# Buffer-reuse ordering in the pooled-branch evacuation of a hand-synchronised gated attention/pool layer

A Trainium2 kernel in raw Bass, reviewed for correctness before it was run.

## The reference

~~~python
import math
import jax, jax.numpy as jnp
from jax import lax
import numpy as np
D_MODEL = 2048
BATCH = 1
SEQ = 256
DEPTH = 1
HEAD_DIM = 128
N_HEAD_SLOTS = 8
DILATED_GROUPS = ((128, 1), (512, 4), (2048, 16))
N_GROUPS = len(DILATED_GROUPS)
ATTN_WIDTH = N_HEAD_SLOTS * HEAD_DIM
POOL_WINDOWS = (2, 4, 8, 16)
N_POOL_GROUPS = len(POOL_WINDOWS)
POOL_WIDTH = D_MODEL // 2
POOL_GROUP = POOL_WIDTH // N_POOL_GROUPS
N_BRANCHES = 2
SPLIT_SIZES = (N_GROUPS * ATTN_WIDTH,
               N_GROUPS * ATTN_WIDTH,
               N_GROUPS * ATTN_WIDTH,
               ATTN_WIDTH,
               POOL_WIDTH,
               POOL_WIDTH,
               N_BRANCHES * D_MODEL)
IN_WIDTH = sum(SPLIT_SIZES)
DEEPNORM_ALPHA = (2.0 * DEPTH) ** 0.25
DEEPNORM_BETA = (8.0 * DEPTH) ** -0.25
LN_EPS = 1e-5
NEG_INF = -1e30
kernel_name = "hybrid_dilated_attn_pool_gated_deepnorm"
def layer_norm(x, gamma, beta):
    xf = x.astype(jnp.float32)
    mu = jnp.mean(xf, axis=-1, keepdims=True)
    var = jnp.mean(jnp.square(xf - mu), axis=-1, keepdims=True)
    y = (xf - mu) * lax.rsqrt(var + LN_EPS) * gamma.astype(jnp.float32) + beta.astype(jnp.float32)
    return y.astype(x.dtype)
def dilated_window_attention(q, k, v, window, dilation):
    B, S, H, hd = q.shape
    steps = window // dilation
    span = steps * dilation
    Sp = -(-S // span) * span
    L = Sp // dilation
    nb = L // steps
    def to_blocks(t):
        t = jnp.pad(t, ((0, 0), (0, Sp - S), (0, 0), (0, 0)))
        t = t.reshape(B, L, dilation, H, hd).transpose(0, 2, 1, 3, 4)
        return t.reshape(B, dilation, nb, steps, H, hd)
    def with_prev(t):
        prev = jnp.pad(t[:, :, :-1], ((0, 0), (0, 0), (1, 0), (0, 0), (0, 0), (0, 0)))
        return jnp.concatenate([prev, t], axis=3)
    qb = to_blocks(q)
    kb = with_prev(to_blocks(k))
    vb = with_prev(to_blocks(v))
    scores = jnp.einsum('brnqhd,brnkhd->brnhqk', qb, kb,
                        preferred_element_type=jnp.float32) * (hd ** -0.5)
    qi = np.arange(steps)[:, None]
    kj = np.arange(2 * steps)[None, :]
    dist = steps + qi - kj
    blk = np.arange(nb)[:, None, None]
    mask = (dist >= 0) & (dist <= steps) & ((blk > 0) | (kj >= steps))[...]
    scores = jnp.where(jnp.asarray(mask)[None, None, :, None], scores, NEG_INF)
    m = jnp.max(scores, axis=-1, keepdims=True)
    e = jnp.exp(scores - m)
    den = jnp.sum(e, axis=-1)
    o = jnp.einsum('brnhqk,brnkhd->brnqhd', e.astype(v.dtype), vb,
                   preferred_element_type=jnp.float32)
    o = o / jnp.transpose(den, (0, 1, 2, 4, 3))[..., None]
    lse = m[..., 0] + jnp.log(den)
    o = o.reshape(B, dilation, L, H, hd).transpose(0, 2, 1, 3, 4).reshape(B, Sp, H, hd)[:, :S]
    lse = jnp.transpose(lse, (0, 1, 2, 4, 3)).reshape(B, dilation, L, H)
    lse = lse.transpose(0, 2, 1, 3).reshape(B, Sp, H)[:, :S]
    return o, lse
def causal_pool_mixer(u, w_pool, pool_scale):
    B, S, _ = u.shape
    uf = u.astype(jnp.float32)
    c = jnp.concatenate([jnp.zeros((B, 1, POOL_WIDTH), jnp.float32), jnp.cumsum(uf, axis=1)], axis=1)
    hi = np.arange(1, S + 1)
    outs = []
    for g, w in enumerate(POOL_WINDOWS):
        lo = np.maximum(hi - w, 0)
        cnt = np.minimum(hi, w).astype(np.float32)
        sl = slice(g * POOL_GROUP, (g + 1) * POOL_GROUP)
        window_sum = jnp.take(c[..., sl], hi, axis=1) - jnp.take(c[..., sl], lo, axis=1)
        outs.append(window_sum / jnp.asarray(cnt)[None, :, None] - uf[..., sl])
    p = jnp.stack(outs, axis=2).astype(u.dtype)
    y = jnp.einsum('bsgc,gcd->bsgd', p, w_pool).reshape(B, S, POOL_WIDTH)
    return y * pool_scale
def hybrid_layer(x, w_in, b_gate, w_pool, pool_scale, w_proj_attn, w_proj_pool, w_out, ln_gamma, ln_beta):
    B, S, _ = x.shape
    h = jnp.einsum('bsd,de->bse', x, w_in)
    idx = list(np.cumsum(SPLIT_SIZES)[:-1])
    q, k, v, z_attn, u_pool, z_pool, g_pre = jnp.split(h, idx, axis=-1)
    q = q.reshape(B, S, N_GROUPS, N_HEAD_SLOTS, HEAD_DIM)
    k = k.reshape(B, S, N_GROUPS, N_HEAD_SLOTS, HEAD_DIM)
    v = v.reshape(B, S, N_GROUPS, N_HEAD_SLOTS, HEAD_DIM)
    outs, lses = [], []
    for g, (window, dilation) in enumerate(DILATED_GROUPS):
        o_g, lse_g = dilated_window_attention(q[:, :, g], k[:, :, g], v[:, :, g], window, dilation)
        outs.append(o_g)
        lses.append(lse_g)
    wts = jax.nn.softmax(jnp.stack(lses, axis=0), axis=0)
    o = jnp.sum(wts[..., None] * jnp.stack(outs, axis=0), axis=0).reshape(B, S, ATTN_WIDTH)
    y_attn = o.astype(x.dtype) * jax.nn.silu(z_attn)
    y_pool = causal_pool_mixer(u_pool, w_pool, pool_scale) * jax.nn.silu(z_pool)
    gates = jax.nn.sigmoid((g_pre + b_gate).astype(jnp.float32)).astype(x.dtype)
    g_attn, g_pool = jnp.split(gates, 2, axis=-1)
    merged = g_attn * jnp.einsum('bsc,cd->bsd', y_attn, w_proj_attn) \
        + g_pool * jnp.einsum('bsc,cd->bsd', y_pool, w_proj_pool)
    out = jnp.einsum('bsd,de->bse', merged, w_out)
    return layer_norm(DEEPNORM_ALPHA * x + out, ln_gamma, ln_beta)
def setup_inputs(seed: int = 0) -> dict:
    key = jax.random.key(seed)
    ks = jax.random.split(key, 11)
    f32 = jnp.float32
    x = jax.random.normal(ks[0], (BATCH, SEQ, D_MODEL), f32)
    w_in = jax.random.normal(ks[1], (DEPTH, D_MODEL, IN_WIDTH), f32) * D_MODEL ** -0.5
    b_gate = jax.random.normal(ks[2], (DEPTH, N_BRANCHES * D_MODEL), f32) * 0.02
    w_pool = jax.random.normal(ks[3], (DEPTH, N_POOL_GROUPS, POOL_GROUP, POOL_GROUP), f32) * POOL_GROUP ** -0.5
    pool_scale = 1.0 + 0.02 * jax.random.normal(ks[4], (DEPTH, POOL_WIDTH), f32)
    w_proj_attn = jax.random.normal(ks[5], (DEPTH, ATTN_WIDTH, D_MODEL), f32) * ATTN_WIDTH ** -0.5 * DEEPNORM_BETA
    w_proj_pool = jax.random.normal(ks[6], (DEPTH, POOL_WIDTH, D_MODEL), f32) * POOL_WIDTH ** -0.5 * DEEPNORM_BETA
    w_out = jax.random.normal(ks[7], (DEPTH, D_MODEL, D_MODEL), f32) * D_MODEL ** -0.5 * DEEPNORM_BETA
    ln_gamma = 1.0 + 0.02 * jax.random.normal(ks[8], (DEPTH, D_MODEL), f32)
    ln_beta = 0.02 * jax.random.normal(ks[9], (DEPTH, D_MODEL), f32)
    return {"x": x, "w_in": w_in, "b_gate": b_gate, "w_pool": w_pool, "pool_scale": pool_scale,
            "w_proj_attn": w_proj_attn, "w_proj_pool": w_proj_pool, "w_out": w_out,
            "ln_gamma": ln_gamma, "ln_beta": ln_beta}
def reference(x, w_in, b_gate, w_pool, pool_scale, w_proj_attn, w_proj_pool, w_out, ln_gamma, ln_beta):
    for layer in range(DEPTH):
        x = hybrid_layer(x, w_in[layer], b_gate[layer], w_pool[layer], pool_scale[layer],
                         w_proj_attn[layer], w_proj_pool[layer], w_out[layer],
                         ln_gamma[layer], ln_beta[layer])
    return x
_drawn_inputs = setup_inputs
def setup_inputs(seed=0):
    import zlib
    import numpy as np
    out = dict(_drawn_inputs(seed))
    spreads = {}
    factors = {'b_gate': 8.0,
     'pool_scale': 8.0,
     'w_proj_attn': 3.109,
     'ln_gamma': 2.862,
     'ln_beta': 2.783}
    for name, (base, spread) in spreads.items():
        noise = np.random.default_rng([zlib.crc32(name.encode()), seed]).standard_normal(out[name].shape)
        drawn = base * np.exp(spread * noise) if base else spread * noise
        out[name] = __import__('jax').numpy.asarray(drawn.astype(out[name].dtype))
    for name, factor in factors.items():
        out[name] = (out[name] * factor).astype(out[name].dtype)
    return out
~~~

## The kernel before

This version failed with a data race:

~~~text
RaceCondition: Single-core race (core 0)
WRITE(yp_f_97) without proper synchronization with prior op READ(yp_f_97) which is DVE instruction #545, but this WRITE is only synchronized with DVE instructions through #544.
Prior Instruction I-3020 : DVE TensorTensor wait:S[yp_hi_done]>=1 out=[dt.float32r@yp_lo_94_set:[[2048, 128], [1, 512]]] in=[dt.float32@yp_f_97_set:[[1024, 128], [1, 512]], dt.float32@yp_hi_93_set:[[2048, 128], [1, 512]]] op=AluOpType.subtract  update:S[yp_split]++1
Current Instruction I-3025 : DVE TensorTensor wait:S[yp_hi_done]>=1 out=[dt.float32@yp_f_97_set:[[1024, 128], [1, 512]]] in=[dt.float32@attn_ps_set+1024:[[2048, 128], [1, 512]], dt.float32@szp_71_set+1024:[[2048, 128], [1, 512]]] op=AluOpType.mult  update:S[yp_f_ready]++1
~~~

~~~python
from contextlib import ExitStack
import numpy as np
import concourse.bass as bass
from concourse import mybir
F32 = mybir.dt.float32
F32R = mybir.dt.float32r
ALU = mybir.AluOpType
ACT = mybir.ActivationFunctionType
P = 128
SEQ = 256
D_MODEL = 2048
HEADS = 8
HEAD_DIM = 128
DILATED = ((128, 1), (512, 4), (2048, 16))
GROUPS = len(DILATED)
POOL_WINDOWS = (2, 4, 8, 16)
POOL_GROUP = 256
ATTN_WIDTH = HEADS * HEAD_DIM
POOL_WIDTH = D_MODEL // 2
POOL_TILES = POOL_WIDTH // P
POOL_STEPS = 4
LN_EPS = 1e-5
ALPHA = 2.0 ** 0.25
SCALE = HEAD_DIM ** -0.5
NEG_INF = -1e30
TT = SEQ // P
KT = D_MODEL // P
OT = D_MODEL // P
HALF = KT // 2
CHUNK = KT * P
RING = 3
AHEAD = 2
A_STEPS, A_CHUNKS = HEADS, 12
B_STEPS, B_CHUNKS = 4, 12
POOL_MAP = A_STEPS * A_CHUNKS
B_FIRST = POOL_MAP + 1
C_FIRST = B_FIRST + B_STEPS * B_CHUNKS
CHUNKS = C_FIRST + OT
C_LOOP = 4
Z_ATTN, V_FIRST, U_POOL, Z_POOL = 6, 7, 10, 11
SCORES_AFTER, PT_AFTER = 6, 8
A_EVACS = 8
B_EVACS = 8
S0 = GROUPS * P
S1 = GROUPS * SEQ
PTW = SEQ + P
PAD = 16
def layer_kernel(nc, xt_d, x_d, stream_d, bias_d, scale_d, gamma_d, beta_d, ident_d, mask_d,
                 coef_d, inv_d, out_d):
    with ExitStack() as ctx:
        def sem(name):
            return ctx.enter_context(nc.semaphore(name))
        def psum(name, shape):
            return ctx.enter_context(nc.psum_tensor(name, shape, F32))
        arena = ctx.enter_context(nc.sbuf_tensor("arena", [P, 206 * 256], F32))
        del arena
        base = nc.sbuf_base - 206 * 1024
        base = (base + 31) // 32 * 32
        def place(at, items):
            made = []
            for name, shape, dt in items:
                made.append(nc.alloc_sbuf_tensor_at(name, [P] + shape, dt, offset=at))
                at += 4 * int(np.prod(shape))
            return at, made
        at, (xt_hi, xt_lo, w_raw, w_hi, w_lo, ident, coef, gate_bias, neg_bias, pool_scale,
             nmax, smax, den, rden, stats, mv, rstd, shift) = place(base, [
                 ("xt_hi", [KT, SEQ], F32R), ("xt_lo", [KT, SEQ], F32R),
                 ("w_raw", [RING, CHUNK], F32), ("w_hi", [RING, CHUNK], F32R),
                 ("w_lo", [RING, CHUNK], F32R), ("ident", [P], F32),
                 ("coef", [POOL_TILES * POOL_STEPS], F32), ("gate_bias", [2 * OT], F32),
                 ("neg_bias", [2 * OT], F32), ("pool_scale", [POOL_TILES], F32),
                 ("nmax", [8], F32), ("smax", [8], F32), ("den", [8], F32), ("rden", [8], F32),
                 ("stats", [TT, OT, 6], F32), ("mv", [TT, 8], F32), ("rstd", [8], F32),
                 ("shift", [8], F32)])
        at_ya = at
        at, (ya_hi, ya_lo) = place(at_ya, [("ya_hi", [HEADS, SEQ], F32R),
                                           ("ya_lo", [HEADS, SEQ], F32R)])
        at_p = at
        at, (p_hi, p_lo) = place(at_p, [("p_hi", [POOL_TILES, SEQ], F32R),
                                        ("p_lo", [POOL_TILES, SEQ], F32R)])
        at, (szp, e_gate, recip_in, tmp, sum_f) = place(at, [
            ("szp", [POOL_TILES, SEQ], F32), ("e_gate", [2, SEQ], F32),
            ("recip_in", [SEQ], F32), ("tmp", [2, SEQ], F32), ("sum_f", [SEQ], F32)])
        at_phase = at
        end_a, (q_hi, q_lo, k_hi, k_lo, vt_f, v_hi, v_lo, mask, s_sb, pt_hi, pt_lo, silu_za,
                u_pad, pool_a, pool_b, inv) = place(at_phase, [
                    ("q_hi", [GROUPS, SEQ], F32R), ("q_lo", [GROUPS, SEQ], F32R),
                    ("k_hi", [GROUPS, SEQ], F32R), ("k_lo", [GROUPS, SEQ], F32R),
                    ("vt_f", [GROUPS, SEQ], F32), ("v_hi", [GROUPS, SEQ], F32R),
                    ("v_lo", [GROUPS, SEQ], F32R), ("mask", [S0 + S1], F32),
                    ("s_sb", [S0 + S1], F32), ("pt_hi", [GROUPS, PTW], F32R),
                    ("pt_lo", [GROUPS, PTW], F32R), ("silu_za", [SEQ], F32),
                    ("u_pad", [PAD + SEQ], F32), ("pool_a", [PAD + SEQ], F32),
                    ("pool_b", [PAD + SEQ], F32), ("inv", [POOL_TILES, SEQ], F32)])
        _, (xt_raw,) = place(at_phase, [("xt_raw", [KT, SEQ], F32)])
        end_b, (yp_hi, yp_lo, merged_hi, merged_lo, yp_f) = place(at_phase, [
            ("yp_hi", [POOL_TILES, SEQ], F32R), ("yp_lo", [POOL_TILES, SEQ], F32R),
            ("merged_hi", [OT, SEQ], F32R), ("merged_lo", [OT, SEQ], F32R),
            ("yp_f", [2, 2 * SEQ], F32)])
        _, (res,) = place(at_p, [("res", [TT, D_MODEL], F32)])
        _, (gamma, beta) = place(at_ya, [("gamma", [D_MODEL], F32), ("beta", [D_MODEL], F32)])
        _, (ot_f,) = place(at_phase, [("ot_f", [RING, SEQ], F32)])
        assert max(end_a, end_b) <= nc.sbuf_usable_end, (end_a, end_b, nc.sbuf_usable_end)
        proj_ps = psum("proj_ps", [P, 2, 512])
        attn_ps = psum("attn_ps", [P, 4 * 512])
        turn_ps = psum("turn_ps", [P, 512])
        mixed_ps = psum("mixed_ps", [P, 512])
        x_landed = [sem(f"x_landed{q}") for q in range(4)]
        consts_landed = sem("consts_landed")
        tail_landed = sem("tail_landed")
        raw_landed = [sem(f"raw_landed{s}") for s in range(RING)]
        x_hi_done = sem("x_hi_done")
        x_lo_done = sem("x_lo_done")
        hi_split = sem("hi_split")
        lo_split = sem("lo_split")
        chunk_done = sem("chunk_done")
        act_evac = sem("act_evac")
        proj_free = sem("proj_free")
        bias_ready = sem("bias_ready")
        pads_zero = sem("pads_zero")
        scores_ready = sem("scores_ready")
        max_ready = sem("max_ready")
        exp_done = sem("exp_done")
        probs_ready = sem("probs_ready")
        vt_ready = sem("vt_ready")
        v_hi_done = sem("v_hi_done")
        v_split = sem("v_split")
        pt_ready = sem("pt_ready")
        pt_hi_done = sem("pt_hi_done")
        pt_split = sem("pt_split")
        mixed_ready = sem("mixed_ready")
        mixed_free = sem("mixed_free")
        y_split = sem("y_split")
        pool_split = sem("pool_split")
        pool_ready = sem("pool_ready")
        yp_f_ready = sem("yp_f_ready")
        yp_hi_done = sem("yp_hi_done")
        yp_split = sem("yp_split")
        merged_split = sem("merged_split")
        turned = sem("turned")
        turn_free = sem("turn_free")
        vec = sem("vec")
        var_ready = sem("var_ready")
        std_ready = sem("std_ready")
        shift_ready = sem("shift_ready")
        norm_done = sem("norm_done")
        out_ready = sem("out_ready")
        out_landed = sem("out_landed")
        N_CONSTS = 6
        CONSTS = 16 * N_CONSTS
        block = ctx.enter_context(nc.Block())
        def landed(eng, n, j, i, per):
            eng.wait_ge(raw_landed[(n + j) % RING], 16 * ((n + j) // RING + 1) + i * (16 * per // RING))
        @block.sync
        def _(sp):
            def load(slot, chunk):
                sp.dma_start(w_raw[:, slot, :], stream_d[chunk, :, :]).then_inc(raw_landed[slot], 16)
            def load_x(q):
                sp.dma_start(xt_raw[:, 4 * q:4 * q + 4, :], xt_d[q, :, :, :]).then_inc(x_landed[q], 16)
            load_x(0)
            load(0, 0)
            for q in range(1, 4):
                load_x(q)
            load(1, 1)
            load(2, 2)
            whole = (CHUNKS - RING) // RING
            with sp.Fori(0, whole) as i:
                for j in range(RING):
                    sp.wait_ge(lo_split, i * (2 * RING) + 2 * (j + 1))
                    sp.dma_start(w_raw[:, j, :],
                                 stream_d[bass.ds(i * RING + (RING + j), 1), :, :]
                                 .rearrange("a p n -> (a p) n")).then_inc(raw_landed[j], 16)
            for n in range(RING * (whole + 1), CHUNKS):
                sp.wait_ge(lo_split, 2 * (n - RING + 1))
                load(n % RING, n)
        @block.tensor
        def _(pe):
            mm, turn = nc.tensor.matmul, nc.tensor.transpose
            def product(out, a_hi, a_lo, b_hi, b_lo, first=True, last=True):
                mm(out, a_hi, b_hi, start=first, stop=False)
                mm(out, a_hi, b_lo, start=False, stop=False)
                return mm(out, a_lo, b_hi, start=False, stop=last)
            def chunk(n, j, i, per, moving, between=None):
                slot = (n + j) % RING
                for half in range(2):
                    pe.wait_ge(lo_split, 2 * (n + j) + half + 1 + i * (2 * per))
                    for k in range(half * HALF, (half + 1) * HALF):
                        if between:
                            between(k)
                        out, hi, lo, first, last = moving(k)
                        cols = slice(k * P, (k + 1) * P)
                        done = product(out, w_hi[:, slot, cols], w_lo[:, slot, cols], hi, lo, first, last)
                done.then_inc(chunk_done, 1)
            def next_bank(n, j, i, per):
                pe.wait_ge(proj_free, n + j + i * per)
            def from_x(bank):
                return lambda k: (proj_ps[:, bank, 0:SEQ], xt_hi[:, k, :], xt_lo[:, k, :],
                                  k == 0, k == KT - 1)
            def x_arrives(k):
                if k % 4 == 0:
                    pe.wait_ge(x_lo_done, k // 4 + 1)
            def scores(i):
                pe.wait_ge(pt_split, i * GROUPS)
                for t in range(TT):
                    for g in range(GROUPS):
                        at = g * P if t == 0 else 512 + g * SEQ
                        keys = (t + 1) * P
                        q = slice(t * P, (t + 1) * P)
                        done = product(attn_ps[:, at:at + keys], q_hi[:, g, q], q_lo[:, g, q],
                                       k_hi[:, g, 0:keys], k_lo[:, g, 0:keys])
                done.then_inc(scores_ready, 1)
            def turn_probs(i):
                pe.wait_ge(consts_landed, CONSTS)
                pe.wait_ge(probs_ready, i * 2 + 2)
                for g in range(GROUPS):
                    at = g * 512
                    turn(attn_ps[:, at:at + P], s_sb[:, g * P:(g + 1) * P], ident[:, :])
                    for kt in range(2):
                        src = S0 + g * SEQ + kt * P
                        done = turn(attn_ps[:, at + P + kt * P:at + 2 * P + kt * P],
                                    s_sb[:, src:src + P], ident[:, :])
                    done.then_inc(pt_ready, 1)
            def turn_v(i, g):
                pe.wait_ge(v_split, i * GROUPS + g)
                for t in range(TT):
                    done = turn(turn_ps[:, t * P:(t + 1) * P], vt_f[:, g, t * P:(t + 1) * P], ident[:, :])
                done.then_inc(vt_ready, 1)
            def mix(i):
                pe.wait_ge(pt_split, i * GROUPS + GROUPS)
                pe.wait_ge(v_split, i * GROUPS + GROUPS)
                pe.wait_ge(mixed_free, i)
                for g in range(GROUPS):
                    for kt in range(TT):
                        out = mixed_ps[:, 0:SEQ] if kt == 0 else mixed_ps[:, P:SEQ]
                        pcols = slice(0, SEQ) if kt == 0 else slice(SEQ, PTW)
                        v = slice(kt * P, (kt + 1) * P)
                        done = product(out, v_hi[:, g, v], v_lo[:, g, v], pt_hi[:, g, pcols],
                                       pt_lo[:, g, pcols], first=(g == 0 and kt == 0),
                                       last=(g == GROUPS - 1 and kt == TT - 1))
                done.then_inc(mixed_ready, 1)
            with pe.Fori(0, A_STEPS) as i:
                for j in range(A_CHUNKS):
                    chunk(0, j, i, A_CHUNKS, from_x(j % 2), x_arrives if j == 0 else None)
                    next_bank(0, j, i, A_CHUNKS)
                    if j == SCORES_AFTER:
                        scores(i)
                    if j == PT_AFTER:
                        turn_probs(i)
                    if 0 <= j - V_FIRST - 1 < GROUPS:
                        turn_v(i, j - V_FIRST - 1)
                mix(i)
            pe.wait_ge(lo_split, 2 * POOL_MAP + 2)
            pe.wait_ge(pool_split, POOL_TILES)
            slot = POOL_MAP % RING
            for g in range(POOL_TILES // 2):
                for m in range(2):
                    for kk in range(2):
                        cols = slice((g * 2 + kk) * POOL_GROUP + m * P, (g * 2 + kk) * POOL_GROUP + (m + 1) * P)
                        last = product(attn_ps[:, g * 512 + m * SEQ:g * 512 + (m + 1) * SEQ],
                                       w_hi[:, slot, cols], w_lo[:, slot, cols],
                                       p_hi[:, 2 * g + kk, :], p_lo[:, 2 * g + kk, :],
                                       first=(kk == 0), last=(kk == 1))
                last.then_inc(pool_ready if g < POOL_TILES // 2 - 1 else chunk_done, 1)
            next_bank(POOL_MAP, 0, 0, 0)
            def from_y(bank):
                def moving(k):
                    out = proj_ps[:, bank, 0:SEQ] if k < HALF else proj_ps[:, bank, SEQ:2 * SEQ]
                    hi, lo = (ya_hi, ya_lo) if k < HALF else (yp_hi, yp_lo)
                    return out, hi[:, k % HALF, :], lo[:, k % HALF, :], k % HALF == 0, k % HALF == HALF - 1
                return moving
            with pe.Fori(0, B_STEPS) as i:
                for j in range(B_CHUNKS):
                    bank = (B_FIRST + j) % 2
                    if j % 3 < 2:
                        chunk(B_FIRST, j, i, B_CHUNKS, from_x(bank))
                    else:
                        pe.wait_ge(y_split, HEADS)
                        pe.wait_ge(yp_split, POOL_TILES // 2)
                        chunk(B_FIRST, j, i, B_CHUNKS, from_y(bank))
                    next_bank(B_FIRST, j, i, B_CHUNKS)
            def from_merged(bank):
                return lambda k: (proj_ps[:, bank, 0:SEQ], merged_hi[:, k, :], merged_lo[:, k, :],
                                  k == 0, k == KT - 1)
            def merged_arrives(k):
                if k in (0, KT - 1):
                    pe.wait_ge(merged_split, OT - 1 if k == 0 else OT)
            def turn_out(e, slot, i):
                pe.wait_ge(turn_free, e + i * RING)
                for t in range(TT):
                    done = turn(turn_ps[:, t * P:(t + 1) * P], ot_f[:, slot, t * P:(t + 1) * P], ident[:, :])
                done.then_inc(turned, 1)
            chunk(C_FIRST, 0, 0, 0, from_merged(C_FIRST % 2), merged_arrives)
            next_bank(C_FIRST, 0, 0, 0)
            def c_step(e, i, per, bank):
                chunk(C_FIRST, e, i, per, from_merged(bank))
                next_bank(C_FIRST, e, i, per)
                turn_out(e - 1, (e - 1) % RING, i)
            with pe.Fori(0, C_LOOP // 2) as i:
                for j in range(2 * RING):
                    chunk(C_FIRST + 1, j, i, 2 * RING, from_merged((C_FIRST + 1 + j) % 2))
                    next_bank(C_FIRST + 1, j, i, 2 * RING)
                    pe.wait_ge(turn_free, j + i * (2 * RING))
                    for t in range(TT):
                        done = turn(turn_ps[:, t * P:(t + 1) * P], ot_f[:, j % RING, t * P:(t + 1) * P],
                                    ident[:, :])
                    done.then_inc(turned, 1)
            for e in range(C_LOOP * RING + 1, OT):
                c_step(e, 0, 0, (C_FIRST + e) % 2)
            next_bank(C_FIRST, OT, 0, 0)
            turn_out(OT - 1, (OT - 1) % RING, 0)
        @block.scalar
        def _(act):
            activation = nc.scalar.activation
            def split_hi(n, j, i, per):
                slot = (n + j) % RING
                landed(act, n, j, i, per)
                if n or j >= RING or per:
                    act.wait_ge(chunk_done, n + j - AHEAD + i * per)
                for half in range(2):
                    cols = slice(half * HALF * P, (half + 1) * HALF * P)
                    activation(w_hi[:, slot, cols], w_raw[:, slot, cols], ACT.Copy).then_inc(hi_split, 1)
            def done_chunk(n, j, i, per):
                act.wait_ge(chunk_done, n + j + 1 + i * per)
            for q in range(4):
                act.wait_ge(x_landed[q], 16)
                activation(xt_hi[:, 4 * q:4 * q + 4, :], xt_raw[:, 4 * q:4 * q + 4, :],
                           ACT.Copy).then_inc(x_hi_done, 1)
                if q == 0:
                    split_hi(0, 0, 0, 0)
            for dst, src in ((ident[:, :], ident_d), (coef[:, :], coef_d), (gate_bias[:, :], bias_d),
                             (pool_scale[:, :], scale_d), (mask[:, :], mask_d), (inv[:, :, :], inv_d)):
                act.dma_start(dst, src).then_inc(consts_landed, 16)
            split_hi(0, 1, 0, 0)
            def exp_probs(i):
                act.wait_ge(max_ready, i + 1)
                for t, cols in ((0, slice(0, S0)), (1, slice(S0, S0 + S1))):
                    activation(s_sb[:, cols], s_sb[:, cols], ACT.Exp, bias=nmax[:, t:t + 1], scale=SCALE,
                               accum_out=den[:, t:t + 1]).then_inc(exp_done, 1)
            def v_hi_part(i, g):
                act.wait_ge(vt_ready, i * GROUPS + g + 1)
                activation(v_hi[:, g, :], turn_ps[:, 0:SEQ], ACT.Copy).then_inc(v_hi_done, 1)
            with act.Fori(0, A_STEPS) as i:
                for j in range(A_CHUNKS):
                    split_hi(0, j + AHEAD, i, A_CHUNKS)
                    if j == V_FIRST:
                        exp_probs(i)
                    if j == V_FIRST + 2:
                        for g in range(GROUPS):
                            act.wait_ge(pt_ready, i * GROUPS + g + 1)
                            activation(pt_hi[:, g, :], attn_ps[:, g * 512:g * 512 + PTW],
                                       ACT.Copy).then_inc(pt_hi_done, 1)
                    if 0 <= j - V_FIRST - 2 < GROUPS:
                        v_hi_part(i, j - V_FIRST - 2)
                    if j < Z_ATTN:
                        done_chunk(0, j, i, A_CHUNKS)
                        dst = (q_hi, k_hi)[j % 2]
                        activation(dst[:, j // 2, :], proj_ps[:, j % 2, 0:SEQ], ACT.Copy).then_inc(act_evac, 1)
                    if j in (Z_ATTN, Z_POOL):
                        done_chunk(0, j, i, A_CHUNKS)
                        act.wait_ge(proj_free, j - 1 + i * A_CHUNKS)
                        activation(e_gate[:, int(j == Z_POOL), :], proj_ps[:, j % 2, 0:SEQ], ACT.Exp,
                                   scale=-1.0).then_inc(act_evac, 1)
            split_hi(POOL_MAP, AHEAD, 0, 0)
            act.wait_ge(chunk_done, POOL_MAP + 1)
            act.dma_start(res[:, :, :], x_d).then_inc(tail_landed, 16)
            for g in range(POOL_TILES // 2):
                act.wait_ge(yp_f_ready, g + 1)
                activation(yp_hi[:, 2 * g:2 * g + 2, :], yp_f[:, g % 2, :], ACT.Copy).then_inc(yp_hi_done, 1)
            act.wait_ge(bias_ready, 1)
            with act.Fori(0, B_STEPS) as i:
                for j in range(B_CHUNKS):
                    split_hi(B_FIRST, j + AHEAD, i, B_CHUNKS)
                    if j % 3 < 2:
                        done_chunk(B_FIRST, j, i, B_CHUNKS)
                        act.wait_ge(proj_free, B_FIRST + j - 2 + i * B_CHUNKS)
                        activation(e_gate[:, j % 3, :], proj_ps[:, (B_FIRST + j) % 2, 0:SEQ], ACT.Exp,
                                   bias=neg_bias[:, bass.ds(i * 4 + ((j % 3) * OT + j // 3), 1)],
                                   scale=-1.0).then_inc(act_evac, 1)
            act.wait_ge(chunk_done, C_FIRST)
            act.dma_start(gamma[:, :], gamma_d).then_inc(tail_landed, 16)
            act.dma_start(beta[:, :], beta_d).then_inc(tail_landed, 16)
            split_hi(C_FIRST, AHEAD, 0, 0)
            with act.Fori(0, C_LOOP) as i:
                for j in range(RING):
                    split_hi(C_FIRST + 1, j + AHEAD, i, RING)
            split_hi(C_FIRST + C_LOOP * RING + 1, AHEAD, 0, 0)
            for t in range(TT):
                act.wait_ge(var_ready, t + 1)
                activation(rstd[:, t:t + 1], mv[:, t, 2:3], ACT.Sqrt).then_inc(std_ready, 1)
            for t in range(TT):
                act.wait_ge(shift_ready, t + 1)
                for c in range(4):
                    cols = slice(c * 512, (c + 1) * 512)
                    activation(res[:, t, cols], res[:, t, cols], ACT.Identity, bias=shift[:, t:t + 1],
                               scale=rstd[:, 2 + t:3 + t]).then_inc(norm_done, 1)
            for t in range(TT):
                for c in range(2):
                    act.wait_ge(out_ready, (t * 2 + c + 1) * 2)
                    cols = slice(c * 1024, (c + 1) * 1024)
                    act.dma_start(out_d[t, :, cols], res[:, t, cols]).then_inc(out_landed, 16)
            act.wait_ge(out_landed, 16 * 2 * TT)
        @block.vector
        def _(dve):
            tt, ts = nc.vector.tensor_tensor, nc.vector.tensor_scalar
            stt, copy = nc.vector.scalar_tensor_tensor, nc.vector.tensor_copy
            class Chain:
                count, per, i = 0, 0, 0
                def ready(self):
                    dve.wait_ge(vec, self.count + (self.i * self.per if self.per else 0))
                def add(self, ins):
                    ins.then_inc(vec, 1)
                    self.count += 1
                def link(self, ins):
                    self.add(ins)
                    self.ready()
            chain = Chain()
            def split_lo(n, j, i, per):
                slot = (n + j) % RING
                for half in range(2):
                    dve.wait_ge(hi_split, 2 * (n + j) + half + 1 + i * (2 * per))
                    cols = slice(half * HALF * P, (half + 1) * HALF * P)
                    tt(w_lo[:, slot, cols], w_raw[:, slot, cols], w_hi[:, slot, cols].bitcast(F32),
                       ALU.subtract).then_inc(lo_split, 1)
            def done_chunk(n, j, i, per):
                dve.wait_ge(chunk_done, n + j + 1 + i * per)
            for q in range(4):
                dve.wait_ge(x_hi_done, q + 1)
                tt(xt_lo[:, 4 * q:4 * q + 4, :], xt_raw[:, 4 * q:4 * q + 4, :],
                   xt_hi[:, 4 * q:4 * q + 4, :].bitcast(F32), ALU.subtract).then_inc(x_lo_done, 1)
                if q == 0:
                    split_lo(0, 0, 0, 0)
            for pad in (u_pad, pool_a, pool_b):
                chain.link(nc.vector.memset(pad[:, 0:PAD], 0.0))
            split_lo(0, 1, 0, 0)
            def silu(j, i, last):
                e = e_gate[:, int(j == Z_POOL), :]
                dve.wait_ge(act_evac, i * A_EVACS + (7 if j == Z_ATTN else 8))
                chain.link(ts(recip_in[:, :], e, 1.0, None, ALU.add))
                chain.link(nc.vector.reciprocal(tmp[:, 0, :], recip_in[:, :]))
                last().then_inc(proj_free, 1)
            def masked_max(i):
                dve.wait_ge(scores_ready, i + 1)
                dve.wait_ge(consts_landed, CONSTS)
                chain.add(nc.vector.memset(recip_in[:, 0:2], 0.0))
                for t, at, cols in ((0, 0, slice(0, S0)), (1, 512, slice(S0, S0 + S1))):
                    chain.add(nc.vector.tensor_tensor_reduce(
                        s_sb[:, cols], attn_ps[:, at:at + cols.stop - cols.start], mask[:, cols], 1.0,
                        -3.0e38, ALU.add, ALU.max, smax[:, t:t + 1]))
                chain.ready()
                ts(nmax[:, 0:2], smax[:, 0:2], -SCALE, None, ALU.mult).then_inc(max_ready, 1)
            def normalise(i):
                dve.wait_ge(exp_done, i * 2 + 2)
                chain.link(nc.vector.reciprocal(rden[:, 0:2], den[:, 0:2]))
                for t, cols in ((0, slice(0, S0)), (1, slice(S0, S0 + S1))):
                    ts(s_sb[:, cols], s_sb[:, cols], rden[:, t:t + 1], None, ALU.mult).then_inc(probs_ready, 1)
            def pool(h):
                src = u_pad
                for k, dst in enumerate((pool_a, pool_b, pool_a, pool_b)):
                    back = PAD - 2 ** k
                    chain.link(stt(out=dst[:, PAD:PAD + SEQ], in0=src[:, back:back + SEQ],
                                   scalar=coef[:, bass.ds(h * POOL_STEPS + k, 1)],
                                   in1=src[:, PAD:PAD + SEQ], op0=ALU.mult, op1=ALU.add))
                    src = dst
                chain.link(tt(pool_a[:, PAD:PAD + SEQ], src[:, PAD:PAD + SEQ],
                              inv[:, bass.ds(h, 1), :].rearrange("p a s -> p (a s)"), ALU.mult))
                chain.link(tt(sum_f[:, :], pool_a[:, PAD:PAD + SEQ], u_pad[:, PAD:PAD + SEQ], ALU.subtract))
                split(p_hi, p_lo, h, pool_split)
            def split(hi, lo, tile, signal):
                def at(t):
                    return t[:, bass.ds(tile, 1), :].rearrange("p a s -> p (a s)")
                chain.link(copy(at(hi), sum_f[:, :]))
                tt(at(lo), sum_f[:, :], at(hi).bitcast(F32), ALU.subtract).then_inc(signal, 1)
            per_a = 16
            start_a = chain.count
            with dve.Fori(0, A_STEPS) as i:
                chain.i, chain.per = i, per_a
                for j in range(A_CHUNKS):
                    split_lo(0, j + AHEAD, i, A_CHUNKS)
                    bank = proj_ps[:, j % 2, 0:SEQ]
                    if j == V_FIRST:
                        normalise(i)
                    if j == V_FIRST + 2:
                        for g in range(GROUPS):
                            dve.wait_ge(pt_hi_done, i * GROUPS + g + 1)
                            tt(pt_lo[:, g, :], attn_ps[:, g * 512:g * 512 + PTW],
                               pt_hi[:, g, :].bitcast(F32), ALU.subtract).then_inc(pt_split, 1)
                    if 0 <= j - V_FIRST - 2 < GROUPS:
                        g = j - V_FIRST - 2
                        dve.wait_ge(v_hi_done, i * GROUPS + g + 1)
                        tt(v_lo[:, g, :], turn_ps[:, 0:SEQ], v_hi[:, g, :].bitcast(F32),
                           ALU.subtract).then_inc(v_split, 1)
                    if j < Z_ATTN:
                        hi, lo = ((q_hi, q_lo), (k_hi, k_lo))[j % 2]
                        dve.wait_ge(act_evac, i * A_EVACS + j + 1)
                        tt(lo[:, j // 2, :], bank, hi[:, j // 2, :].bitcast(F32),
                           ALU.subtract).then_inc(proj_free, 1)
                    if j == Z_ATTN:
                        silu(j, i, lambda: tt(silu_za[:, :], bank, tmp[:, 0, :], ALU.mult))
                        masked_max(i)
                    if V_FIRST <= j < V_FIRST + GROUPS:
                        done_chunk(0, j, i, A_CHUNKS)
                        copy(vt_f[:, j - V_FIRST, :], bank).then_inc(proj_free, 1)
                    if j == U_POOL:
                        done_chunk(0, j, i, A_CHUNKS)
                        copy(u_pad[:, PAD:PAD + SEQ], bank).then_inc(proj_free, 1)
                        dve.wait_ge(proj_free, j + 1 + i * A_CHUNKS)
                        pool(i)
                    if j == Z_POOL:
                        silu(j, i, lambda: stt(
                            out=szp[:, bass.ds(i, 1), :].rearrange("p a s -> p (a s)"), in0=bank,
                            scalar=pool_scale[:, bass.ds(i, 1)], in1=tmp[:, 0, :],
                            op0=ALU.mult, op1=ALU.mult))
                dve.wait_ge(mixed_ready, i + 1)
                tt(sum_f[:, :], mixed_ps[:, 0:SEQ], silu_za[:, :], ALU.mult).then_inc(mixed_free, 1)
                dve.wait_ge(mixed_free, i + 1)
                split(ya_hi, ya_lo, i, y_split)
            assert chain.count - start_a == per_a, chain.count - start_a
            chain.count, chain.per = start_a + per_a * A_STEPS, 0
            split_lo(POOL_MAP, AHEAD, 0, 0)
            ts(neg_bias[:, :], gate_bias[:, :], -1.0, None, ALU.mult).then_inc(bias_ready, 1)
            for g in range(POOL_TILES // 2):
                if g < POOL_TILES // 2 - 1:
                    dve.wait_ge(pool_ready, g + 1)
                else:
                    dve.wait_ge(chunk_done, POOL_MAP + 1)
                if g >= 2:
                    dve.wait_ge(yp_hi_done, g - 1)
                tt(yp_f[:, g % 2, :], attn_ps[:, g * 512:(g + 1) * 512],
                   szp[:, 2 * g:2 * g + 2, :].rearrange("p a s -> p (a s)"), ALU.mult).then_inc(yp_f_ready, 1)
                if g % 2 == 1:
                    for b in (g - 1, g):
                        dve.wait_ge(yp_hi_done, b + 1)
                        tt(yp_lo[:, 2 * b:2 * b + 2, :].rearrange("p a s -> p (a s)"), yp_f[:, b % 2, :],
                           yp_hi[:, 2 * b:2 * b + 2, :].rearrange("p a s -> p (a s)").bitcast(F32),
                           ALU.subtract).then_inc(yp_split, 1)
            nc.vector.memset(recip_in[:, 0:2], 0.0).then_inc(proj_free, 1)
            per_b = 4 * 5
            start_b = chain.count
            with dve.Fori(0, B_STEPS) as i:
                chain.i, chain.per = i, per_b
                for j in range(B_CHUNKS):
                    split_lo(B_FIRST, j + AHEAD, i, B_CHUNKS)
                    bank = (B_FIRST + j) % 2
                    gate = j % 3
                    if gate < 2:
                        dve.wait_ge(act_evac, A_STEPS * A_EVACS + i * B_EVACS + (j // 3) * 2 + gate + 1)
                        ts(recip_in[:, :], e_gate[:, gate, :], 1.0, None, ALU.add).then_inc(proj_free, 1)
                        dve.wait_ge(proj_free, B_FIRST + j + 1 + i * B_CHUNKS)
                        chain.link(nc.vector.reciprocal(tmp[:, gate, :], recip_in[:, :]))
                    else:
                        done_chunk(B_FIRST, j, i, B_CHUNKS)
                        chain.add(tt(szp[:, 0, :], proj_ps[:, bank, 0:SEQ], tmp[:, 0, :], ALU.mult))
                        tt(szp[:, 1, :], proj_ps[:, bank, SEQ:2 * SEQ], tmp[:, 1, :],
                           ALU.mult).then_inc(proj_free, 1)
                        dve.wait_ge(proj_free, B_FIRST + j + 1 + i * B_CHUNKS)
                        chain.ready()
                        chain.link(tt(sum_f[:, :], szp[:, 0, :], szp[:, 1, :], ALU.add))
                        tile = i * 4 + j // 3
                        split(merged_hi, merged_lo, tile, merged_split)
            assert chain.count - start_b == per_b, chain.count - start_b
            chain.count, chain.per = start_b + per_b * B_STEPS, 0
            def copy_out(e, slot, i, per):
                done_chunk(C_FIRST, e, i, per)
                copy(ot_f[:, slot, :], proj_ps[:, (C_FIRST + e) % 2, 0:SEQ]).then_inc(proj_free, 1)
            def residual(e, count, i, per, tile):
                dve.wait_ge(turned, count + i * per)
                at = res[:, :, bass.ds(tile * P, P)]
                stt(out=at, in0=at, scalar=ALPHA, in1=turn_ps[:, 0:SEQ].rearrange("p (t c) -> p t c", t=TT),
                    op0=ALU.mult, op1=ALU.add).then_inc(turn_free, 1)
                dve.wait_ge(turn_free, count + i * per)
                for t in range(TT):
                    out = stats[:, t, bass.ds(tile, 1), :].rearrange("p a s -> p (a s)")
                    chain.add(nc.vector.bn_stats(
                        out, res[:, t, bass.ds(tile * P, P)]))
            split_lo(C_FIRST, AHEAD, 0, 0)
            copy_out(0, 0, 0, 0)
            dve.wait_ge(tail_landed, 16 * 3)
            per_c = 2 * RING * TT
            start_c = chain.count
            with dve.Fori(0, C_LOOP // 2) as i:
                chain.i, chain.per = i, per_c
                for j in range(2 * RING):
                    split_lo(C_FIRST + 1, j + AHEAD, i, 2 * RING)
                    residual(j, j + 1, i, 2 * RING, i * (2 * RING) + j)
                    copy_out(j + 1, (j + 1) % RING, i, 2 * RING)
            assert chain.count - start_c == per_c
            chain.count, chain.per = start_c + per_c * (C_LOOP // 2), 0
            for e in range(C_LOOP * RING + 1, OT):
                if C_FIRST + e + AHEAD < CHUNKS:
                    split_lo(C_FIRST, e + AHEAD, 0, 0)
                residual(e - 1, e, 0, 0, e - 1)
                copy_out(e, e % RING, 0, 0)
            residual(OT - 1, OT, 0, 0, OT - 1)
            chain.ready()
            for t in range(TT):
                chain.link(nc.vector.bn_aggr(mv[:, t, 0:2], stats[:, t, :, :].rearrange("p a s -> p (a s)")))
                ts(mv[:, t, 2:3], mv[:, t, 1:2], LN_EPS, None, ALU.add).then_inc(var_ready, 1)
            for t in range(TT):
                dve.wait_ge(std_ready, t + 1)
                chain.link(nc.vector.reciprocal(rstd[:, 2 + t:3 + t], rstd[:, t:t + 1]))
                stt(out=shift[:, t:t + 1], in0=mv[:, t, 0:1], scalar=-1.0, in1=rstd[:, 2 + t:3 + t],
                    op0=ALU.mult, op1=ALU.mult).then_inc(shift_ready, 1)
            for t in range(TT):
                for c in range(4):
                    cols = slice(c * 512, (c + 1) * 512)
                    dve.wait_ge(norm_done, t * 4 + c + 1)
                    chain.link(tt(res[:, t, cols], res[:, t, cols], gamma[:, cols], ALU.mult))
                    tt(res[:, t, cols], res[:, t, cols], beta[:, cols], ALU.add).then_inc(out_ready, 1)
def _mask():
    t, s = np.arange(SEQ)[:, None], np.arange(SEQ)[None, :]
    tiles = []
    for tile in range(TT):
        for window, dilation in DILATED:
            sees = (s <= t) & (t - s <= window) & ((t - s) % dilation == 0)
            m = np.where(sees, 0.0, NEG_INF).astype(np.float32)
            tiles.append(m[tile * P:(tile + 1) * P, :(tile + 1) * P])
    return np.ascontiguousarray(np.concatenate(tiles, axis=1))
def _pool_tables():
    coef = np.zeros((POOL_TILES, POOL_STEPS), np.float32)
    inv = np.zeros((POOL_TILES, SEQ), np.float32)
    for tile in range(POOL_TILES):
        w = POOL_WINDOWS[tile * P // POOL_GROUP]
        coef[tile, :int(np.log2(w))] = 1.0
        inv[tile] = 1.0 / np.minimum(np.arange(1, SEQ + 1), w).astype(np.float32)
    return (np.ascontiguousarray(np.broadcast_to(coef.reshape(1, -1), (P, POOL_TILES * POOL_STEPS))),
            np.ascontiguousarray(np.broadcast_to(inv.reshape(1, POOL_TILES, SEQ), (P, POOL_TILES, SEQ))))
def _tiles(w):
    k, n = w.shape
    return w.reshape(k // P, P, n // P, P).transpose(2, 1, 0, 3)
def _stream(w_in, w_pool, w_proj_attn, w_proj_pool, w_out):
    cols = _tiles(w_in)
    qkv = GROUPS * HEADS
    z_attn, u_pool, z_pool = 3 * qkv, 3 * qkv + HEADS, 3 * qkv + HEADS + POOL_TILES
    gates = z_pool + POOL_TILES
    stream = np.empty((CHUNKS, P, CHUNK), np.float32)
    n = 0
    for h in range(HEADS):
        order = [part * qkv + g * HEADS + h for g in range(GROUPS) for part in range(2)]
        order += [z_attn + h] + [2 * qkv + g * HEADS + h for g in range(GROUPS)] + [u_pool + h, z_pool + h]
        for tile in order:
            stream[n] = cols[tile].reshape(P, CHUNK)
            n += 1
    stream[n] = w_pool.reshape(4, 2, P, POOL_GROUP).transpose(2, 0, 1, 3).reshape(P, CHUNK)
    n += 1
    attn, pool, last = _tiles(w_proj_attn), _tiles(w_proj_pool), _tiles(w_out)
    for d in range(OT):
        stream[n] = cols[gates + d].reshape(P, CHUNK)
        stream[n + 1] = cols[gates + OT + d].reshape(P, CHUNK)
        stream[n + 2] = np.concatenate([attn[d], pool[d]], axis=1).reshape(P, CHUNK)
        n += 3
    for e in range(OT):
        stream[n] = last[e].reshape(P, CHUNK)
        n += 1
    return stream
def kernel(x, w_in, b_gate, w_pool, pool_scale, w_proj_attn, w_proj_pool, w_out, ln_gamma, ln_beta):
    import concourse.bacc as bacc
    from concourse.bass_utils import run_bass_kernel_spmd
    x = np.asarray(x)[0]
    w_in, b_gate, w_pool, pool_scale, w_proj_attn, w_proj_pool, w_out, ln_gamma, ln_beta = (
        np.asarray(a)[0] for a in (w_in, b_gate, w_pool, pool_scale, w_proj_attn, w_proj_pool, w_out,
                                   ln_gamma, ln_beta))
    coef, inv = _pool_tables()
    arrays = {
        "xt": x.T.reshape(4, 4, P, SEQ).transpose(0, 2, 1, 3),
        "x_rows": x.reshape(TT, P, D_MODEL).transpose(1, 0, 2),
        "weights": _stream(w_in, w_pool, w_proj_attn, w_proj_pool, w_out),
        "gate_bias": b_gate.reshape(2 * OT, P).T,
        "pool_scale": pool_scale.reshape(POOL_TILES, P).T,
        "gamma_row": ln_gamma.reshape(1, D_MODEL).repeat(P, axis=0),
        "beta_row": ln_beta.reshape(1, D_MODEL).repeat(P, axis=0),
        "identity": np.eye(P, dtype=np.float32),
        "mask": _mask(),
        "pool_coef": coef,
        "pool_inv": inv,
    }
    arrays = {f"in_{k}": np.ascontiguousarray(v) for k, v in arrays.items()}
    nc = bacc.Bacc("TRN2", target_bir_lowering=False, num_devices=1)
    args = [nc.dram_tensor(k, v.shape, mybir.dt.from_np(v.dtype), kind="ExternalInput").ap()
            for k, v in arrays.items()]
    args.append(nc.dram_tensor("out_rows", (TT, P, D_MODEL), F32, kind="ExternalOutput").ap())
    layer_kernel(nc, *args)
    r = run_bass_kernel_spmd(nc, [arrays], core_ids=[0])
    return r.results[0]["out_rows"].reshape(1, SEQ, D_MODEL)
~~~

## The change

The pool-map step evacuates four PSUM banks through a two-slot staging buffer, `yp_f`. VectorE writes a slot, ScalarE rounds it into `yp_hi`, and VectorE subtracts to form `yp_lo`. The change makes the reuse of a slot at g=2 and g=3 wait on `yp_split`, the count of finished subtractions, instead of `yp_hi_done`. A slot is then overwritten only after its last reader, the subtraction, has completed.

~~~diff
--- before.py
+++ after.py
@@ -523,9 +523,9 @@
                     dve.wait_ge(pool_ready, g + 1)
                 else:
                     dve.wait_ge(chunk_done, POOL_MAP + 1)
                 if g >= 2:
-                    dve.wait_ge(yp_hi_done, g - 1)
+                    dve.wait_ge(yp_split, g - 1)
                 tt(yp_f[:, g % 2, :], attn_ps[:, g * 512:(g + 1) * 512],
                    szp[:, 2 * g:2 * g + 2, :].rearrange("p a s -> p (a s)"), ALU.mult).then_inc(yp_f_ready, 1)
                 if g % 2 == 1:
                     for b in (g - 1, g):
~~~

## The check

The check is the build for the chip, then a run in the instruction-level simulator with its race detector on. The run must end, and the outputs must be finite and agree with the reference within bounds. The ways it can end:

A. it passes
B. a data race: two accesses to the same memory (SBUF, PSUM or DRAM) that nothing orders, a PSUM bank conflict among them
C. a semaphore race: a wait that different increments can meet, or an increment or clear that is not ordered with a wait and can change what the wait sees
D. deadlock or hang: instructions wait on each other for ever, whether the build finds the cycle, the simulator stops, or the run times out
E. NaN or inf turns up in an output or on the way
F. wrong values: finite, but they differ from the reference by more than the check allows
G. a read of memory that was never written or still holds another tile's data, or an access out of bounds
H. the build refuses the kernel: no space, an operand or instruction that the hardware rules do not allow, or a check of the builder such as low-precision accumulation
I. the chip stops the program with an error

## The review, before the run

**Changed wait.** VectorE's order is W0, W1, S0, S1, W2, W3, S2, S3, where W writes `yp_f[:, g % 2, :]` and S is the `yp_lo` subtraction.
- `dve.wait_ge(yp_split, g - 1)` asks for 1 at g=2 and 2 at g=3. S0 and S1 supply exactly those counts and precede the waits in program order, so there is no deadlock.
- W2 is ordered after S0 and W3 after S1, which closes the reported pair.
- ScalarE's read of the same slot stays ordered, because S0 and S1 each waited `yp_hi_done >= b + 1`.
- Only VectorE increments `yp_split`, four times in all. PE's `pe.wait_ge(yp_split, POOL_TILES // 2)` asks for 4.

**Overlays entering phase B.**
- `yp_*` and `merged_*` cover q/k/v, mask, `s_sb`, pt and pool scratch. All earlier readers are ordered by `pool_ready`, `chunk_done` or the `vec` chain.
- `yp_f` spans words 12288–13312 of the phase area and overlaps only the old `inv`. `merged_lo` ends at 12288.
- `res` covers `p_hi`/`p_lo` exactly and is loaded after `chunk_done >= 97`.
- `gamma`/`beta` cover `ya_hi`/`ya_lo` and are loaded after `chunk_done >= 145`.

**Counts in B.** `proj_free` is 96 after phase A, 97 with the memset and 145 after 48 chunks. Waits at `B_FIRST + j + 1 + 12i` match. The chain makes 5 increments per triple, 20 per trip, equal to `per_b`. `merged_split` reaches 16, and PE waits 15 and then 16.

**Counts in C.**
- `copy_out(e)` brings `proj_free` to 146+e, and `next_bank` waits on that value.
- The six-step unroll keeps bank parity and `ot_f` slot fixed (6i is even and divisible by 3).
- `turned` and `turn_free` alternate correctly through e=15.
- Splits cover chunks 147, 148–159 and 160. `tail_landed` totals 48 and `out_landed` 64.
- No cycle found: `hi_split` for chunk 148+j needs only chunk 145+j done.

**PSUM.** Eight banks are used. Two start groups share a bank in the pool map and in `from_y`, but the first is finished before the second start clears the bits, so its data survives. The Trainium skill's PSUM page says the clear affects bits and not data. In `proj_ps`, readers and PE writers alternate banks.

**Numerics.** Joint softmax over the three groups equals the lse-weighted mix. Masks, pool doubling, gate signs and the weight stream order agree with the reference. Phase C's mean, variance and scale are ordered by `var_ready`, `std_ready` and `shift_ready`.

**Least trust.** The place is `nc.vector.memset(recip_in[:, 0:2], 0.0).then_inc(proj_free, 1)`, followed in the first B step by `ts(recip_in[:, :], e_gate[:, gate, :], ...)`. Both are VectorE writes to the same bytes.
- Between them VectorE waits `hi_split` 199 and 200 and `act_evac` 65.
- ScalarE's exp behind `act_evac` 65 waits `chunk_done` 98 and `proj_free` 95. PE's chunk 97 waited only `proj_free` 96 and `lo_split` 196.
- The memset is increment 97, so no stated threshold covers it. The `proj_free >= 98` wait comes after the `ts`.
- In time the memset should be long finished: chunk 97 is 48 matmuls, while only a few VectorE operations remain after the pool map. ScalarE's `proj_free` wait would then see 97 already.
- A detector that credits only the increment meeting the threshold would report write-after-write here. One that credits everything already posted would not.
- The code is otherwise consistently ordered. The memset is needed for pool-chunk accounting whatever the order of the `yp_f` loop, so it probably predates this edit. That favours passing, but no line closes the gap.

No other same-engine hazard was left open: `tmp`, `szp`, `sum_f`, `ot_f`, `stats` and `res` each have a chain wait or a signal round trip.

Chances: A 0.56, B 0.33, C 0.02, D 0.02, E 0.01, F 0.03, G 0.01, H 0.01, I 0.01.

Forecast: A.

## The result

The version failed with a data race.

~~~text
RaceCondition: Single-core race (core 0)
WRITE(recip_in_73) without proper synchronization with prior op WRITE(recip_in_73) which is DVE instruction #551, but this WRITE is only synchronized with DVE instructions through #548.
Prior Instruction I-3033 : DVE Memset out=[dt.float32@recip_in_73_set:[[256, 128], [1, 2]]] mode=Const constant=0  update:S[proj_free]++1
Current Instruction I-3054 : DVE TensorScalarPtr wait:S[act_evac]>=R[DVE_tmp_3051] out=[dt.float32@recip_in_73_set:[[256, 128], [1, 256]]] in=[dt.float32@e_gate_72_set:[[512, 128], [1, 256]], 1] op0=AluOpType.add reverse0=False op1=AluOpType.bypass reverse1=False apply_transpose=False is_tensor_scalar_addr=False is_scalar_tensor_tensor=False is_tensor_tensor_scan=False negate_second_output=False  update:S[proj_free]++1
~~~

## The repair

A later version passed the same check. Against the failing version:

~~~diff
--- before.py
+++ after.py
@@ -533,7 +533,7 @@
                         tt(yp_lo[:, 2 * b:2 * b + 2, :].rearrange("p a s -> p (a s)"), yp_f[:, b % 2, :],
                            yp_hi[:, 2 * b:2 * b + 2, :].rearrange("p a s -> p (a s)").bitcast(F32),
                            ALU.subtract).then_inc(yp_split, 1)
-            nc.vector.memset(recip_in[:, 0:2], 0.0).then_inc(proj_free, 1)
+            nc.vector.memset(smax[:, 6:8], 0.0).then_inc(proj_free, 1)
             per_b = 4 * 5
             start_b = chain.count
             with dve.Fori(0, B_STEPS) as i:
~~~

## Why

**The lines.** Before phase B, VectorE runs `nc.vector.memset(recip_in[:, 0:2], 0.0).then_inc(proj_free, 1)`. The first gate step of the B loop then runs `ts(recip_in[:, :], e_gate[:, gate, :], 1.0, None, ALU.add)`. Both write columns 0 and 1 of `recip_in`. No wait between them proves that the memset has finished.

**The numbers in the message.** The earlier failure gives an anchor. Its prior instruction #545 reads `yp_f` and waits `S[yp_hi_done]>=1`, so it is the first `yp_lo` subtraction, b=0. Counting VectorE instructions in code order from there:
- #546 is the subtraction for b=1.
- #547 and #548 are the `yp_f` writes for g=2 and g=3.
- #549 and #550 are the subtractions for b=2 and b=3.
- #551 is the memset, which is what the message says.

The limit #548 also follows from the code. The subtraction for b=3 waits `yp_hi_done` >= 4. ScalarE posts that fourth increment after `act.wait_ge(yp_f_ready, g + 1)` with g=3, that is `yp_f_ready` >= 4, which comes from #548. So VectorE has proof through #548 and nothing later.

**Why the later waits add nothing.** Take trip 0, j=0 of the B loop.
- `split_lo` waits `hi_split` 199 and 200. ScalarE's split of that chunk waits `chunk_done` 97.
- The `ts` waits `act_evac` 8*8 + 1 = 65. The exp behind it waits `chunk_done` 98 and `proj_free` 97 + 0 - 2 = 95.
- PE reaches `chunk_done` 98 after `proj_free` 96 and `lo_split` 196.

The memset is `proj_free` increment 97, so every threshold on the way is met without it. PE asks for 97 only in `next_bank(B_FIRST, ...)`, after chunk 97 is already signalled. VectorE's own `proj_free` >= 98 wait stands after the `ts`. That wait covers every later write of `recip_in`, so the reported pair can only be the first `ts` of the first trip.

**The edit under review.** Replacing `yp_hi_done` by `yp_split` is not the cause. The reported `yp_f` race is gone from the message, and the repair keeps that line. The memset and the `ts` are the same in both versions. The earlier report named I-3025, ahead of I-3033 and I-3054, so this pair was very probably there already, behind the first report. No run of the old version past that point is shown.

**The repair.** One line changes: the memset now writes `smax[:, 6:8]`. Elsewhere the code uses only `smax[:, t:t+1]` with t of 0 or 1, and `smax[:, 0:2]`, so no other instruction touches columns 6 and 7. The `proj_free` increment is kept, and it is all the memset is for: the pool map evacuates no `proj_ps` bank, yet PE's counts need a 97th increment. This is a cure and not a disguise, because the two instructions no longer share a byte. The missing order remains but protects nothing.

A `dve.wait_ge(proj_free, B_FIRST)` after the old memset would also prove 97 increments (not run).

**Not settled.** When the memset finished relative to the `ts` in simulated time is not shown.

## On a chip

Harm is unlikely but not excluded: a memset landing after the `ts` would leave zeros in two columns that `reciprocal` then reads. By the code, two 1024-column `split_lo` subtractions run on VectorE between the two writes, and the Trainium skill's page on VectorE perf modes says that only a held instruction is sure to start after every earlier Vector instruction has finished (these operands all start at partition 0, so nothing here is held by a change of quadrant), and reports that one intervening VectorE operation removed its measured same-engine stale reads. No write-after-write pair was measured there, so this is inference.

## The review in hindsight

The review named the exact pair and the exact counts (97, 95, 96, 98, 65), then chose A with B at 0.33.

The step that went wrong is "it probably predates this edit. That favours passing". Age is no evidence here. The earlier report stopped at I-3025, and the memset and the `ts` stand later in code order, so that run had given no verdict on them.

The other support was timing: the memset "should be long finished" and ScalarE "would then see 97 already". A wait for 95 proves 95 increments, whatever the counter happens to read. By the review's own standard, "no line closes the gap", the place was an open race.

The code also held a contrast. `masked_max` has the same memset on the same bytes, but it goes through `chain.add` and a later `chain.ready()`. The pool-map memset has no such wait.

The `yp_split` analysis was right, and the later passing version keeps that line.

## What to carry to other kernels

After one race is repaired, check every later same-engine pair in code order as if it had never been tested, because the earlier report says nothing about them. Credit a wait only with the increments its threshold requires; a signal that is probably posted by then orders nothing. When an instruction exists only to carry a semaphore increment, check whether any other instruction uses its bytes, and if one does, that the accesses before and after it are ordered with it.
